# A change to a kernel

A Trainium2 kernel in raw Bass. Each change is traced through the code before it is run; then its result is given, and at the end why.

## The inputs

From the reference program:

~~~python
D_MODEL = 1024
BATCH = 1
SEQ = 256
DEPTH = 2
CHUNK = 64
Q_BLOCK = 128
N_A_LAYERS = DEPTH // 2
N_B_LAYERS = DEPTH - N_A_LAYERS
SSM_GROUP = 16
SSM_GROUPS = D_MODEL // SSM_GROUP
SSM_STATE = 64
DT_MIN = 0.001
DT_MAX = 0.1
N_HEADS = 16
QK_NOPE_DIM = 64
QK_ROPE_DIM = 32
V_HEAD_DIM = 64
Q_LORA_RANK = 256
KV_LORA_RANK = 256
ROPE_THETA = 10000.0
ATTN_SCALE = 1.0 / math.sqrt(QK_NOPE_DIM + QK_ROPE_DIM)
D_FF = ((8 * D_MODEL + 3 * 256 - 1) // (3 * 256)) * 256
EPS = 1e-6
DEPTH_2 = 1
N_META = 16
BLOCK_Q = 128
META_PAD = BLOCK_Q - N_META
ATTN_HEADS = 8
HEAD_DIM = 64
ATTN_WIDTH = ATTN_HEADS * HEAD_DIM
CONV_GROUPS = 8
CONV_WIDTH = 512
CONV_K = 3
D_FF_2 = 2816
NORM_EPS = 1e-6
IN_SPLITS = (ATTN_WIDTH, ATTN_WIDTH, ATTN_WIDTH, ATTN_HEADS,
             CONV_WIDTH, CONV_WIDTH, CONV_WIDTH, D_MODEL, D_MODEL)
IN_COLS = ATTN_WIDTH * 3 + ATTN_HEADS + CONV_WIDTH * 3 + D_MODEL * 2
_drawn_inputs = setup_inputs
def setup_inputs(seed=0):
    out = dict(first_inputs(seed))
    for name, value in second_inputs(seed + 1).items():
        if name != "x":
            out[name + "_2"] = value
    return out
def setup_inputs(seed=0):
    import zlib
    import numpy as np
    out = dict(_drawn_inputs(seed))
    spreads = {}
    factors = {'norm1_g': 8.0,
     'norm2_g': 4.294,
     's5_lam_re': 200.0,
     's5_log_dt': 2.708,
     's5_b_re': 3.537,
     's5_b_im': 3.44,
     's5_c_re': 3.438,
     's5_c_im': 3.49,
     's5_b_glu': 8.0,
     'kv_ada_b': 6.524,
     'kv_norm_g': 8.0,
     'kv_a_norm_g': 8.0,
     'k_nope_norm_g': 8.0,
     'k_rope_norm_g': 8.0,
     'mla_q_norm_g': 8.0,
     'mla_q_nope_norm_g': 8.0,
     'mla_q_rope_norm_g': 8.0,
     'b_forget_2': 95.088,
     'g_ffn2_post_2': 16.714,
     'meta_tokens_2': 6.545,
     'g_ffn1_pre_2': 8.0,
     'g_ffn1_post_2': 8.0,
     'g_mix_pre_2': 4.634,
     'g_mix_post_2': 7.512,
     'g_ffn2_pre_2': 3.071}
    for name, (base, spread) in spreads.items():
        noise = np.random.default_rng([zlib.crc32(name.encode()), seed]).standard_normal(out[name].shape)
        drawn = base * np.exp(spread * noise) if base else spread * noise
        out[name] = __import__('jax').numpy.asarray(drawn.astype(out[name].dtype))
    for name, factor in factors.items():
        out[name] = (out[name] * factor).astype(out[name].dtype)
    return out
~~~

## The kernel

This version passes the check below. Parts that the changes do not touch are left out, as marked.

~~~python
import math
import numpy as np
import concourse.bass as bass
from concourse import mybir
from contextlib import ExitStack
D = 1024
SEQ = 256
NMETA = 16
TALL = SEQ + NMETA
F = 2816
P = 128
KT = D // P
# ... lines 13 to 80 left out
def build(nc, A, out):
# ... lines 82 to 85 left out
    with ctx:
# ... lines 87 to 418 left out
        def _(act):
# ... lines 420 to 475 left out
            def silu_ffn(f):
                T, u0, base = FFN_TOK[f], AT[FFNS[f]], MT * f
                def pair(j, p, q, i=None):
# ... lines 479 to 494 left out
                    if f == 0 and j < len(ADA_FFN0):
                        row_copy(ADA_FRONT + j)
# ... lines 497 to 528 left out
            act.dma_start(LROW[0:PAIRS, 2, 0:2], A["s5_log_dt"][0].rearrange("(k two) -> k two", two=2)).then_inc(S["s5_loaded"], 16)
            act.dma_start(CROW[:, :], A["c"].rearrange("a (k p) -> (a k) p", p=P)).then_inc(S["c_loaded"], 16)
            act.dma_start(SG[0:NMETA, :, :, :].rearrange("p a b c -> p (a b c)")[:, 0:D], A["meta_tokens_2"]).then_inc(S["meta_loaded"], 16)
            act.dma_start(BF[:, :], A["b_forget_2"].rearrange("a h -> h a")).then_inc(S["bf_loaded"], 16)
            act.wait_ge(S["s5_loaded"], 48)
            nc.scalar.activation(LROW[0:PAIRS, 3, 0:2], LROW[0:PAIRS, 2, 0:2], ACT.Exp).then_inc(S["lrow_act"], 1)
            act.wait_ge(S["lrow_dve"], 1)
            nc.scalar.activation(LROW[0:PAIRS, 6, :], LROW[0:PAIRS, 4, :], ACT.Exp).then_inc(S["lrow_act"], 1)
            act.wait_ge(S["const_loaded"], 16)
            act.wait_ge(S["lrow_dve"], 2)
            nc.scalar.activation(LROW[0:PAIRS, 10, :], LROW[0:PAIRS, 8, :], ACT.Sin).then_inc(S["lrow_act"], 1)
            nc.scalar.activation(LROW[0:PAIRS, 11, :], LROW[0:PAIRS, 9, :], ACT.Sin, scale=-1.0, bias=hpi[0:PAIRS])\
                .then_inc(S["lrow_act"], 1)
            act.wait_ge(S["cact_ready"], 1)
            nc.scalar.activation(CACT[:, :], PS[:, 4, 0:KT], ACT.Silu).then_inc(S["cexp_ready"], 1)
            act.wait_ge(S["xt_ready"], 4)
            squares(0)
            half = [CN[:, C_HALF + g:C_HALF + g + 1] for g in range(2)]
            def row_copy(s):
                if s < ADA_FRONT or s >= ADA_LAST:
                    act.wait_ge(S["unit_done"], ada_unit(s) + 2)
                else:
                    act.wait_ge(S["ada_rows"], s - ADA_FRONT + 1)
                if s >= 2:
                    act.wait_ge(S["ada_cols"], s - 1)
                if ADA_FRONT <= s < ADA_FRONT + len(ADA_FFN0):
                    n = s - ADA_FRONT
                    b = 4 * ((n + 1) % 2) + 2
                    if n >= 1:
                        act.wait_ge(S["ada_cols"], s)
                        nc.scalar.copy(MODR[:, 4 * n - 4:4 * n], PS[:, b, 0:4])
                    src = PS[:, b:b + 2, SEQ:]
                else:
                    src = PS[:, 4 if s < ADA_FRONT else 7, :].rearrange("p (h c) -> p h c", h=2)
                nc.scalar.copy(ROWS[:, s % 2, :].rearrange("p (h c) -> p h c", h=2), src).then_inc(S["row_copied"], 1)
            def c_compact():
                act.wait_ge(S["meta_used"], 1)
                act.wait_ge(S["ct_ready"], 1)
                for i, sign in enumerate((1.0, -1.0)):
                    for g in range(2):
                        rows = slice(64 * g, 64 * g + 64)
                        src = PS[rows, 2 * i:2 * i + 2, :].rearrange("p b (q g c) -> p (b q) g c", g=2, c=GCH)[:, :, g, :]
                        ins = nc.scalar.activation(CRE[rows, i, :, :], src, ACT.Copy, scale=sign)
                ins.then_inc(S["ct_used"], 1)
            def b_blocks(k):
                if k is None:
                    act.wait_ge(S["b_loaded"], 32)
                elif k >= 2:
                    act.wait_ge(S["bt_ready"], 2 * k - 2)
                for i in range(2):
                    if k is not None:
                        act.wait_ge(S["b_pow"], 2 * k + i + 1)
                    src = (BRAW if k is None else BPOW[:, 2 * (k % 2):2 * (k % 2) + 2, :, :])[:, i, :, :]
                    dst = BD[:, i, :, :] if k is None else BDK[:, k % 2, :].rearrange("p (i k c) -> p i k c", i=2, c=32)[:, i, :, :]
                    for g in range(2):
                        ins = nc.scalar.activation(dst[:, :, g * GCH:(g + 1) * GCH], src, ACT.Copy, scale=half[g])
                ins.then_inc(S["bd_zero" if k is None else "bd_exp"], 1)
            def c_blocks(k):
                act.wait_ge(S["c_pow"], k + 1)
                for i in range(2):
                    for g in range(2):
                        dst = CT4[k][i].rearrange("p k (q g c) -> p (k q) g c", g=2, c=GCH)[:, :, g, :]
                        ins = nc.scalar.activation(dst, CSET[:, 2 * (k % 2) + i, :, :], ACT.Copy, scale=half[g])
                ins.then_inc(S["ct_exp"], 1)
            def bt_out(k):
                for i in range(2):
                    act.wait_ge(S["bt_ready"], 2 * k + i + 1)
                    src = PS[:, 2 * i:2 * i + 2, :].rearrange("p b (k n) -> p (b k) n", n=P)
                    nc.scalar.copy(BT4[k][i], src).then_inc(S["bt_used"], 1)
            def k_out(d):
                act.wait_ge(S["k_ready"], d + 1)
                nc.scalar.copy(KW4[d], PS[:, 5:7, :].rearrange("p b (k c) -> p (b k) c", c=P)).then_inc(S["k_used"], 1)
            def gelu(kt):
                act.wait_ge(S["y_ready"], kt + 1)
                nc.scalar.activation(SQ[:, kt, 0:SEQ], PS[:, 5 + kt % 2, 0:SEQ], ACT.Gelu_apprx_tanh).then_inc(S["gelu_read"], 1)
                act.wait_ge(S["gelu_read"], kt + 1)
                nc.scalar.copy(HH[:, kt, 0:SEQ], SQ[:, kt, 0:SEQ]).then_inc(S["gelu_hi"], 1)
            std(0)
            c_compact()
            row_copy(0)
# ... lines 609 to 626 stand in the diff
            c_blocks(3)
            for d in range(1, CHUNK):
                k_out(d)
            gelu(0)
            gelu(1)
            for kt in range(2, 6):
                row_copy(4 + kt)
                gelu(kt)
            gelu(6)
            gelu(7)
            act.wait_ge(S["bu_ready"], KT)
            w_highs("glu", 0, 1, 2, 3)
            for c in range(4):
                act.wait_ge(S["unit_done"], AT["glu"] + c + 1)
                if c >= 2:
                    act.wait_ge(S["res_ready"], KT * R_GLU + 2 * (c - 1))
                for half in range(2):
                    nc.scalar.activation(SG[:, c % 2, half, 0:SEQ], PS[:, 2 * (c % 2) + half, 0:SEQ], ACT.Sigmoid,
                                         bias=vec("s5_b_glu", 2 * c + half)).then_inc(S["sig_ready"], 1)
                if c < 2:
                    w_highs("ffn0", c)
            squares(1)
            std(1)
            high(1, ADA_SHIFT2)
            w_highs("ffn0", 2, 3)
            silu_ffn(0)
            squares(2)
            std(2)
            act.dma_start(POSI[NOPE:QK1, :], A["positions"].broadcast_to([ROPE, SEQ])).then_inc(S["pos_loaded"], 16)
            for m in range(KT):
                act.wait_ge(S["hk_scaled"], m + 1)
                nc.scalar.activation(HK[:, m, :], HK[:, m, :], ACT.Identity, bias=MOD[:, KV_SHIFT + m:KV_SHIFT + m + 1])\
                    .then_inc(S["hk_ready"], 1)
            shift(2, 48 + ADA_SHIFT1)
            act.wait_ge(S["rope_ang"], 1)
            nc.scalar.activation(SINQ[NOPE:QK1, :], POSF[NOPE:QK1, 0, :], ACT.Sin)
            nc.scalar.activation(COSQ[NOPE:QK1, :], POSF[NOPE:QK1, 1, :], ACT.Sin, scale=-1.0, bias=hpi[NOPE:QK1])\
                .then_inc(S["rope_sin"], 1)
            act.wait_ge(S["unit_done"], AT["kva"] + 1)
            nc.scalar.preload_act_table_set("natural_log_exp_and_others")
            for b in range(3):
                rows = P if b < 2 else QK1
                nc.scalar.activation(SQ[0:rows, b, 0:SEQ], PS[0:rows, b, 0:SEQ], ACT.Square).then_inc(S["kv_sq"], 1)
            act.wait_ge(S["unit_done"], AT["dq"] + 1)
            for b in range(3, 5):
                nc.scalar.activation(SQ[:, b, 0:SEQ], PS[:, b, 0:SEQ], ACT.Square).then_inc(S["kv_sq"], 1)
            act.wait_ge(S["kv_stat"], 1)
            nc.scalar.activation(STD[:, :], PS[:, 5, :], ACT.Ln, bias=eps)
            link(nc.scalar.activation(SDH[0:QK1, 0, 0:SEQ], PS[0:QK1, 6, 0:SEQ], ACT.Ln, bias=eps[0:QK1]))
            nc.scalar.activation(STD[:, :], STD[:, :], ACT.Exp, scale=-0.5).then_inc(S["kv_std"], 1)
            nc.scalar.activation(SDH[0:QK1, 0, 0:SEQ], SDH[0:QK1, 0, 0:SEQ], ACT.Exp, scale=-0.5).then_inc(S["kv_std"], 1)
            row_copy(ADA_LAST)
            row_copy(ADA_LAST + 1)
            for s in range(17):
                if s < 16:
                    rows = NOPE if s < 8 else QK1
                    act.wait_ge(S["hp_raw"], s + 1)
                    if s >= 2:
                        act.wait_ge(S["hp_stat"], s - 1)
                    h = 2 * (s % 8)
                    raw = (KH if s < 8 else QH)[0:rows, h:h + 2, :].rearrange("p a t -> p (a t)")
                    nc.scalar.activation(SQH[0:rows, s % 2, :], raw, ACT.Square).then_inc(S["hp_sq"], 1)
                if s in (4, 8):
                    c = s // 4 - 1
                    act.wait_ge(S["unit_done"], AT["kvb"] + c + 1)
                    for tt in range(2):
                        nc.scalar.copy(VT[:, tt, c * 512:(c + 1) * 512], PS[:, 6 + tt, :]).then_inc(S["v_copied"], 1)
                if s >= 1:
                    s1 = s - 1
                    rows = NOPE if s1 < 8 else QK1
                    act.wait_ge(S["hp_stat"], s1 + 1)
                    if s1 == 0:
                        act.wait_ge(S["kv_norm"], 1)
                    nc.scalar.activation(SDH[0:rows, s1, :], PS[0:rows, 2 + s1 % 2, :], ACT.Ln, bias=eps[0:rows]).then_inc(S["hp_ln"], 1)
                    if s1 % 4 == 3:
                        sd = SDH[0:rows, s1 - 3:s1 + 1, :]
                        act.wait_ge(S["hp_ln"], s1 + 1)
                        nc.scalar.activation(sd, sd, ACT.Exp, scale=-0.5).then_inc(S["hp_std"], 1)
            for h in range(HEADS1 + 3):
                if h < HEADS1:
# ... lines 707 to 718 left out
                if h % 2 == 1 and h <= 11:
                    row_copy(ADA_LAST + 2 + h // 2)
# ... lines 721 to 1412 left out
        def _(pe):
# ... lines 1414 to 1574 left out
                            if c == 3 and h == 2:
                                token_major(0, 6)
                            down(c, None, h)
                        if c == 1:
                            for b in range(4):
                                for m in range(4):
                                    t0 = NMETA + (b // 2) * P
                                    ins = nc.tensor.transpose(PS[:, b, m * P:(m + 1) * P], X[:, 4 * (b % 2) + m, t0:t0 + P], ident)
                                ins.then_inc(S["xo_ready"], 1)
                    token_major(6, 8)
                    return
                with pe.Fori(0, 2) as i:
                    for c in range(2):
                        pe.wait_ge(S["res_ready"], i * 4 + (KT * FFN_OUT[f] + 2 * c - 2))
                        if f == 0 and c == 1:
                            pe.wait_ge(S["mod_raw"], 1)
                        for h in range(4):
                            if c == 0 and h == 3:
                                pe.wait_ge(S["hid_lo"], hb + MT)
                            down(c, i, h)
            def token_major(m0, m1):
                pe.wait_ge(S["xo_copied"], 4)
                for m in range(m0, m1):
                    pe.wait_ge(S["yg_ready"], m + 1)
                    for a in range(2):
                        c = m % 4 * P
                        ins = nc.tensor.transpose(PS[:, 2 * a + m // 4, c:c + P], H[:, m, a * P:(a + 1) * P], ident)
                    if m == KT - 1:
                        ins.then_inc(S["yo_ready"], 4)
                for m in range(m0, m1):
                    pe.wait_ge(S["norm_sq"], KT * 9 + m + 1)
                    for a in range(2):
                        ins = mm(PS[:, STAT_BANK[9] + a, SEQ:SEQ + 1], SQ[:, m, a * P:(a + 1) * P], ones1024[:, 0:1], m == 0, m == KT - 1)
                if m1 == KT:
                    ins.then_inc(S["norm_stat"], 1)
            pe.wait_ge(S["const_loaded"], 16)
            pe.wait_ge(S["c_loaded"], 16)
            nc.tensor.transpose(PS[:, 4, 0:KT], CROW[:, :], ident[0:KT, 0:KT]).then_inc(S["cact_ready"], 1)
            pe.wait_ge(S["x_loaded"], 16)
            for m in range(KT):
                for a in range(2):
                    c = (m % 2) * SEQ + a * P
                    ins = nc.tensor.transpose(PS[:, m // 2, c:c + P], XIN[:, a, m * P:(m + 1) * P], ident)
                if m % 2:
                    ins.then_inc(S["xt_ready"], 1)
            pe.wait_ge(S["lrow_dve"], 3)
            for i, r in enumerate((6, 7, 9, 11, 15, 5, 16, 13)):
                ins = nc.tensor.transpose(PS[:, 6, i * PAIRS:(i + 1) * PAIRS], LROW[0:PAIRS, r, :], ident[0:PAIRS, 0:PAIRS])
            ins.then_inc(S["lam_ready"], 1)
            pe.wait_ge(S["meta_loaded"], 16)
            pe.wait_ge(S["lam_used"], 1)
            meta = SG[0:NMETA, :, :, :].rearrange("p a b c -> p (a b c)")
            for m in range(KT):
                ins = nc.tensor.transpose(PS[:, 6, m * NMETA:(m + 1) * NMETA], meta[:, m * P:(m + 1) * P], ident[0:NMETA, 0:NMETA])
            ins.then_inc(S["meta_ready"], 1)
            pe.wait_ge(S["cm_loaded"], 64)
            pe.wait_ge(S["res_ready"], KT)
            for i in range(2):
                for k in range(KT):
                    ins = nc.tensor.transpose(PS[:, 2 * i + k // 4, (k % 4) * P:(k % 4 + 1) * P], CRAW[:, i, k, :], ident)
            ins.then_inc(S["ct_ready"], 1)
            stat(0)
            pe.wait_ge(S["cexp_ready"], 1)
            ada_rows(0)
            def bt_of(k):
                for i in range(2):
                    pe.wait_ge(S["bd_exp"], k + 1)
                    if k == 0:
                        pe.wait_ge(S["ct_used"], 1)
                    else:
                        pe.wait_ge(S["bt_used"], 2 * k + i - 1)
                    for kt in range(KT):
                        src = BDK[:, k % 2, (i * KT + kt) * P:(i * KT + kt + 1) * P]
                        ins = nc.tensor.transpose(PS[:, 2 * i + kt // 4, (kt % 4) * P:(kt % 4 + 1) * P], src, ident)
                    ins.then_inc(S["bt_ready"], 1)
            bt_of(0)
            pe.wait_ge(S["vrow_loaded"], 16 * (len(VROWS) + 4))
            pe.wait_ge(S["meta_used"], 1)
            for i in range(2):
                ins = nc.tensor.transpose(PS[:, 6, i * P:(i + 1) * P], VROW[:, i, :], ident)
# ... lines 1655 to 1662 stand in the diff
                if kt < 4:
                    pe.wait_ge(S["bt_used"], 2 * CHUNK)
                else:
                    pe.wait_ge(S["prod_ready"], 8)
                for a in range(2):
                    for t in range(CHUNK):
                        for q in range(4):
                            rows = slice(32 * q, 32 * q + 32)
                            at = (kt % 4 * 2 + a) * NCH
                            u = H[rows, kt, 0:SEQ].rearrange("p (j t) -> p j t", t=CHUNK)[:, :, t]
                            ins = mm(PS[:, q, at:at + NCH], BT4[CHUNK - 1 - t][a][rows, kt, :], u, t == 0, t == CHUNK - 1)
                ins.then_inc(S["bu_ready"], 1)
            def taps(d):
                pe.wait_ge(S["bd_zero"], 1)
                pe.wait_ge(S["ct_exp"], d + 1)
                if d == 0:
                    pe.wait_ge(S["late_loaded"], 16)
                    pe.wait_ge(S["norm_std"], 1)
                    pe.wait_ge(S["tr_used"], 1)
                    for b in (5, 6):
                        mm(PS[:, b, :], CN[:, C_MASK + P:C_MASK + 2 * P], CN[:, C_ID:C_ID + 512], True, True)
                else:
                    pe.wait_ge(S["k_used"], d)
                for kt in range(KT):
                    for i in range(2):
                        for q in range(4):
                            rows = slice(32 * q, 32 * q + 32)
                            c0 = kt % 4 * P + 32 * q
                            ins = mm(PS[rows, 5 + kt // 4, c0:c0 + 32], BD[:, i, 4 * kt + q, :], CT4[d][i][:, kt, rows], i == 0, i == 1)
                ins.then_inc(S["k_ready"], 1)
            def y_of(kt):
                pe.wait_ge(S["s_done"], kt + 1)
                pe.wait_ge(S["k_used"], CHUNK)
                if kt >= 2:
                    pe.wait_ge(S["gelu_read"], kt - 1)
                y = PS[:, 5 + kt % 2, 0:SEQ].rearrange("p (j t) -> p j t", t=CHUNK)
                u = H[:, kt, 0:SEQ].rearrange("p (j t) -> p j t", t=CHUNK)
                for d in range(CHUNK):
                    mm(y[:, :, d:], KW4[d][:, kt, :], u[:, :, 0:CHUNK - d], d == 0, False)
                for t in range(CHUNK):
                    for i in range(2):
                        for q in range(4):
                            rows = slice(32 * q, 32 * q + 32)
                            ins = mm(y[rows, 1:, t], CT4[t][i][:, kt, rows], PC2[kt % 4][:, q, i, 0:NCH - 1], False,
                                     t == CHUNK - 1 and i == 1)
                ins.then_inc(S["y_ready"], 1)
            for kt in range(4):
                b_u(kt)
            ada_rows(4)
            taps(0)
            ada_cols(4)
            ada_rows(5)
            for kt in range(4, KT):
                b_u(kt)
            ada_cols(5)
            for d in range(1, CHUNK):
                taps(d)
            y_of(0)
            y_of(1)
            for kt in range(2, 6):
                ada_rows(4 + kt)
                y_of(kt)
                ada_cols(4 + kt)
            y_of(6)
            y_of(7)
            for c in range(4):
                if c >= 2:
                    pe.wait_ge(S["sig_ready"], 2 * (c - 1))
                linear3(AT["glu"] + c, [2 * (c % 2), 2 * (c % 2) + 1], (HH, HL), SEQ, first=("gelu_ready", 0) if c == 0 else None)
            stat(1)
            ffn(0)
            stat(2)
            u = AT["kva"]
            loaded(u)
            w = slot(u, KT, 288)
            for b, (c0, n) in enumerate(((0, P), (P, P), (192, QK1))):
                for k in range(KT):
                    if b == 0:
                        pe.wait_ge(S["hk_ready"], k + 1)
                    if b == 0 and k == 0:
# ... lines 1743 to 1990 left out
~~~

## The check

Each version is built for the chip and then run in the instruction-level simulator with its race detector on. The run must end, and the outputs must be finite and agree with the reference within bounds. A version can fail by a data race, a semaphore race, a deadlock, NaN or inf, wrong values, a read of memory that it has not written, or a refusal by the build. The simulator fills memory that was never written with NaN and refuses most reads of bytes that still belong to an earlier tile.

## Change 1, to the kernel above

~~~diff
--- before.py
+++ after.py
@@ -609,18 +609,21 @@
             b_blocks(0)
             for k in range(1, CHUNK):
                 b_blocks(k)
-                row_copy(k)
+                if k < 3:
+                    row_copy(k)
                 bt_out(k - 1)
             bt_out(3)
+            row_copy(3)
             shift(0, ADA_SHIFT1)
             b_blocks(None)
             act.wait_ge(S["turn_cos"], 1)
             nc.scalar.activation(by_pair(SIN), by_pair(COS), ACT.Sin, scale=2 * PI_IN)
             link(nc.scalar.activation(by_pair(COS), by_pair(COS), ACT.Abs))
             nc.scalar.activation(by_pair(COS), by_pair(COS), ACT.Sin, scale=-TWO_PI, bias=hpi).then_inc(S["turn_sin"], 1)
+            c_blocks(0)
+            c_blocks(1)
             row_copy(4)
-            for k in range(3):
-                c_blocks(k)
+            c_blocks(2)
             row_copy(5)
             nc.scalar.activation(RMUL[:, :, 1:], R4[:, 0, :].unsqueeze(2).broadcast_to([P, PAIRS, NCH - 1]), ACT.Copy)
             nc.scalar.activation(RMUL[:, :, 0:1], R4[:, 0, :].unsqueeze(2), ACT.Copy, scale=0.0).then_inc(S["r_ready"], 1)
@@ -1655,8 +1658,11 @@
             ins.then_inc(S["tr_ready"], 1)
             for k in range(1, CHUNK):
                 ada_cols(k - 1)
+                if k == 3:
+                    bt_of(k)
                 ada_rows(k)
-                bt_of(k)
+                if k < 3:
+                    bt_of(k)
             ada_cols(3)
             def b_u(kt):
                 pe.wait_ge(S["h_ready"], kt + 1)
~~~

### Trace

1. The diff, in order.
 - ACT hunk, loop `k` in 1..3: `row_copy(k)` runs only for `k < 3`. `row_copy(3)` moves after `bt_out(3)`. It touches bank 4, `ROWS[:, 1, :]`, and semaphores `unit_done`, `ada_cols`, `row_copied`.
 - ACT hunk, second part: `c_blocks(0)` and `c_blocks(1)` move ahead of `row_copy(4)`, and `c_blocks(2)` stays after it. They touch `CSET`, `CT4[0..2]`, `c_pow`, `ct_exp`.
 - PE hunk: for `k == 3`, `bt_of(3)` moves ahead of `ada_rows(3)`, both after `ada_cols(2)`. It touches banks 0-3, `BDK[:, 1]`, `bd_exp`, `bt_used`, `bt_ready`, and bank 4 through the ada rows.

2. The kernel's chunk value. `bt_out(3)` follows `for k in range(1, CHUNK)`, and `b_u` waits `bt_used >= 2 * CHUNK`. Each `bt_out` adds 2, and the printed calls are k = 0..3, eight increments in all. The kernel's `CHUNK` is therefore 4, not the reference's 64, so both loops have trips 1, 2, 3.

3. First and middle trips, k = 1 and 2. ACT runs `b_blocks(k)`, `row_copy(k)`, `bt_out(k-1)`. PE runs `ada_cols(k-1)`, `ada_rows(k)`, `bt_of(k)`. These are unchanged. After trip 2, ACT has issued `row_copied` up to 3 and `bt_used` up to 4, and PE has issued `bt_ready` up to 6.

4. Last trip on ACT. `b_blocks(3)` waits `bt_ready >= 4`, met by `bt_of(1)`, and `b_pow >= 7` and `8`, which another engine produces. It writes `BDK[:, 1]`, last read by `bt_of(1)`, whose completion is that same count 4. It raises `bd_exp` to 4. `bt_out(2)` then waits `bt_ready >= 5` and `6`, met by `bt_of(2)`, and raises `bt_used` to 6.

5. Last trip on PE. `ada_cols(2)` needs the copied row 2, and `row_copy(2)` is already behind ACT. `bt_of(3)` waits `bd_exp >= 4`, then `bt_used >= 5` and `6`. Could `bt_of(3)` wait for a copy that sits behind `row_copy(3)`? The counts come from `b_blocks(3)` and `bt_out(2)`, both before `row_copy(3)` on ACT. The suspicion closes there.

6. `bt_out(3)` waits `bt_ready >= 7` and `8`. With the old PE order and the new ACT order, `ada_rows(3)` would precede these; now `bt_of(3)` comes first. Neither order needs `row_copied` 4 to produce count 8. `bt_used` reaches 8. PE then runs `ada_rows(3)`. Its body is left out, and the bank-4 reuse needs the copy of row 2, which is `row_copied` 3 and already issued.

7. `row_copy(3)` waits `unit_done >= ada_unit(3) + 2`, raised by `ada_rows(3)`, and `ada_cols >= 2`, raised by `ada_cols(1)`. It reads bank 4 and writes `ROWS` slot 1, last read by `ada_cols(1)`. PE's `ada_cols(3)` comes after `ada_rows(3)` and waits for that copy. There is no loop: ACT needs PE's rows, PE's columns need ACT's copy, and nothing between them points backward.

8. Can the interchange upset a counter? `bt_of` increments only `bt_ready` and `ada_rows` is the side that raises `unit_done`, so each semaphore keeps its own sequence. `row_copied` still goes 0, 1, 2, 3, 4 in the same row order.

9. PSUM. `bt_of(3)` writes banks 0-3. The copy of row 3 reads bank 4. The Trainium skill's PSUM page makes two engines on one bank and quadrant at once an error. While ACT reads banks 2-3 for `bt_out(3)`, PE can now run `ada_rows(3)`, which fills bank 4 according to the source in `row_copy`. Those are different banks. `b_u(0)` writes banks 0-3 only after `bt_used >= 8`, so it cannot meet `bt_out(3)`.

10. `shift(0, ADA_SHIFT1)` and the norm need the early modulation columns. Its body is left out, but it still stands after `row_copy(3)` on ACT, as before, so every row it could depend on has been handed to PE. `turn_cos` is waited at the same place relative to all rows.

11. Second ACT part. `c_blocks(0)` waits `c_pow >= 1` and `c_blocks(1)` waits `c_pow >= 2`. `CSET` slots are 0-1 for k = 0 and 2-3 for k = 1, so the first two powers need no `ct_exp` for slot reuse. `c_blocks(2)` waits `c_pow >= 3`, whose slot reuse needs at most `ct_exp` 1, given by `c_blocks(0)` before it.

12. Could `c_pow` 1 or 2 be held until `row_copy(4)`? On PE, `ada_rows(4)` follows `b_u(0..3)`, then `taps(0)`, then `ada_cols(4)`. `taps(0)` waits `ct_exp >= 1`, now supplied sooner. `ada_cols(4)` waits for row 4's copy, which now waits only for `c_pow` 2. A deadlock requires the producer of `c_pow` 2 to wait on `c_blocks(1)` or on something held behind it, such as `ada_cols` 5, `prod_ready` beyond the first half, or `r_ready`. The producer's queue is left out, so this stays a residual possibility that no printed line supports.

13. Does the move drop an ordering for `CT4[0]` and `CT4[1]`? Formerly the `unit_done` wait of `row_copy(4)` placed those writes after `b_u(0..3)`. The PE reads in that window include `ROWS`, `BT4`, `H` and the ada weights. `b_u(4..7)` reads `BT4` after `taps(0)` read `CT4[0]`, and formerly ran with `CT4[0..2]` already allowed to be written, so `BT4` and `H` do not share bytes with them. `BDK` is finished by `bt_ready` 8, waited in `bt_out(3)`. Allocation of the weight slots is left out.

14. `c_blocks` reads `CSET` and `half`, whose rebinding to an integer happens later in the glu loop. `c_blocks(0)` runs before it, and that order is the same as before. Engine, shapes and dtypes of every operand are unchanged, so the build has nothing new to refuse.

15. Weighing. The printed waits form no cycle, and no bank or slot loses its guard. The riskiest new access is ACT writing `CT4[0]` and `CT4[1]` before `ada_rows(4)` completes. It is closed on the data side by `act.wait_ge(S["c_pow"], k + 1)` and the reader by `pe.wait_ge(S["ct_exp"], d + 1)`. The residual risks are the unseen `c_pow` producer and a hidden overlay of `CT4`. The forecast is a pass.

Verdict before the run: it passes the check (chance of passing: 80 in 100).

### Result

The version passed the check. It also gave the right result on a Trainium2 chip.

## Why change 1 passed

A near version deadlocked:

~~~text
DeadlockException: Deadlock detected!
simulate(): machine quiescent with 31 timeline(s) still parked — deadlock:
  core 0 I-2449: parked on SemWait { wait: SyncWait { sync_type: semaphore, id: 150, ant_name: Some("ada_cols"), wait_mode: sem_ge_imm, wait_value: Some(4), wait_reg: None }, receive_overhead_ns: 7 }
  core 0 I-4562: parked on SemWait { wait: SyncWait { sync_type: semaphore, id: 124, ant_name: Some("bt_used"), wait_mode: sem_ge_imm, wait_value: Some(5), wait_reg: None }, receive_overhead_ns: 29 }
[cut]
~~~

From that version to this one:

~~~diff
--- before.py
+++ after.py
@@ -610,5 +610,6 @@
             for k in range(1, CHUNK):
                 b_blocks(k)
-                row_copy(k)
+                if k < 3:
+                    row_copy(k)
                 bt_out(k - 1)
             bt_out(3)
~~~

PE now runs `bt_of(3)` before `ada_rows(3)`. It waits `bt_used` at `2 * k + i - 1`, which is 5 and 6 for k = 3. Counts 1 to 4 come from `bt_out(0)` and `bt_out(1)`; 5 and 6 come only from `bt_out(2)`. So nothing ahead of `bt_out(2)` on ACT may wait for `ada_rows(3)`. The line `if k < 3:` ensures that, with `row_copy(3)` placed after `bt_out(3)`.

The near version calls `row_copy(k)` at k = 3 too, before `bt_out(2)`. That copy waits `unit_done` for the rows that PE fills in `ada_rows(3)`, now behind `bt_of(3)`. ACT waits for PE's rows and PE waits for ACT's `bt_used` 5: a cycle. I-4562, parked on `bt_used` with value 5, is the first `bt_used` wait of `bt_of(3)`. I-2449, parked on `ada_cols` 4, is likely a downstream waiter, since the fourth count needs `ada_cols(3)`, also behind `bt_of(3)`. ACT's own parked wait is not in the uncut part. The body of `ada_rows` is left out, so its raising of `unit_done` is inferred. The deciding rule, in-order waits on each queue, comes from the code and the message.

The trace in hindsight. Step 5 decided it, naming the `bt_used` cycle that the near version met. Step 12 is false in "which now waits only for `c_pow` 2": `row_copy(4)` still waits `unit_done` and `ada_cols` at 3, and now also stands behind `c_blocks(1)`. Step 13 is false in "so `BT4` and `H` do not share bytes with them": `b_u(4..7)` reads only kt 4 to 7, so kt 0 to 3 is not shown clear. The pass settles both doubts in the simulator, the `c_pow` producer and the `CT4` overlay; the chip gave the right result. Steps 6 to 10, 12 and 13 leaned on left-out bodies or allocation.

To carry over. When two blocks swap on one engine's in-order queue, list the waits of the block moved forward and check that no instruction ahead of their producers on the other engine waits for the block moved back.
